# A change to a kernel

A Trainium2 kernel in raw Bass. Each change is traced through the code before it is run; then its result is given, and at the end why.

## The inputs

From the reference program:

~~~python
D_MODEL = 2048
BATCH = 1
SEQ = 256
DEPTH = 1
DEC_BATCH = 8
DEC_SEQ = 8
PAST_LEN = 2048
PAGE_SIZE = 128
A_WIDTH = D_MODEL // 4
A_GROUPS = 4
A_DIM = A_WIDTH // A_GROUPS
CHUNK = 128
B_WIDTH = D_MODEL // 2
B_HEAD_DIM = 64
B_HEADS = B_WIDTH // B_HEAD_DIM
M_WIDTH = D_MODEL // 4
M_HEADS = 4
M_HEAD_DIM = M_WIDTH // M_HEADS
N_MEM = 256
DILATIONS = ((128, 1), (512, 4), (2048, 16))
WINDOW_MAX = 2048
N_BUCKETS = 32
MAX_DISTANCE = 2048
N_GROUPS = 4
EXPERTS_PER_GROUP = 8
N_EXPERTS = N_GROUPS * EXPERTS_PER_GROUP
TOP_K = 2
EXPERT_FF = D_MODEL // 8
IN_COLS = 2 * A_WIDTH + 3 * B_WIDTH + M_WIDTH
EPS = 1e-6
kernel_name = "hybrid_gmlp_dilated_memory_hmoe_step"
_drawn_inputs = setup_inputs
def setup_inputs(seed: int = 0) -> dict:
    key = jax.random.key(seed)
    ks = jax.random.split(key, 32)
    f32 = jnp.float32
    def nrm(k, shape, scale=1.0):
        return jax.random.normal(k, shape, f32) * scale
    def gain(k, shape):
        return 1.0 + 0.01 * jax.random.normal(k, shape, f32)
    wb = min(WINDOW_MAX, PAST_LEN)
    dsc = D_MODEL ** -0.5
    return {
        "x_prompt": nrm(ks[0], (BATCH, SEQ, D_MODEL)),
        "x_sample": nrm(ks[1], (DEC_BATCH, DEC_SEQ, D_MODEL)),
        "mem_prompt": nrm(ks[2], (BATCH, N_MEM, D_MODEL)),
        "cache_win_k": nrm(ks[3], (DEPTH, DEC_BATCH, wb, B_HEADS, B_HEAD_DIM)),
        "cache_win_v": nrm(ks[4], (DEPTH, DEC_BATCH, wb, B_HEADS, B_HEAD_DIM)),
        "cache_mem_k": nrm(ks[5], (DEPTH, DEC_BATCH, N_MEM, M_HEADS, M_HEAD_DIM)),
        "cache_mem_v": nrm(ks[6], (DEPTH, DEC_BATCH, N_MEM, M_HEADS, M_HEAD_DIM)),
        "rel_bias": nrm(ks[7], (N_BUCKETS, B_HEADS), 0.2),
        "g_mix": gain(ks[8], (DEPTH, D_MODEL)),
        "w_in": nrm(ks[9], (DEPTH, D_MODEL, IN_COLS), dsc),
        "g_av": gain(ks[10], (DEPTH, A_GROUPS, A_DIM)),
        "w_s": nrm(ks[11], (DEPTH, A_GROUPS, CHUNK, CHUNK), CHUNK ** -0.5),
        "b_s": nrm(ks[12], (DEPTH, A_GROUPS, CHUNK), 0.1),
        "g_qb": gain(ks[13], (DEPTH, B_HEAD_DIM)),
        "g_kb": gain(ks[14], (DEPTH, B_HEAD_DIM)),
        "g_qm": gain(ks[15], (DEPTH, M_HEAD_DIM)),
        "g_km": gain(ks[16], (DEPTH, M_HEAD_DIM)),
        "g_mem": gain(ks[17], (DEPTH, D_MODEL)),
        "w_mem_kv": nrm(ks[18], (DEPTH, D_MODEL, 2 * M_WIDTH), dsc),
        "w_out": nrm(ks[19], (DEPTH, D_MODEL, D_MODEL), dsc),
        "g_ffn": gain(ks[20], (DEPTH, D_MODEL)),
        "w_router_group": nrm(ks[21], (DEPTH, D_MODEL, N_GROUPS), dsc),
        "w_router_expert": nrm(ks[22], (DEPTH, N_GROUPS, D_MODEL, EXPERTS_PER_GROUP), dsc),
        "w_gate": nrm(ks[23], (DEPTH, N_EXPERTS, D_MODEL, EXPERT_FF), dsc),
        "w_up": nrm(ks[24], (DEPTH, N_EXPERTS, D_MODEL, EXPERT_FF), dsc),
        "w_down": nrm(ks[25], (DEPTH, N_EXPERTS, EXPERT_FF, D_MODEL), EXPERT_FF ** -0.5),
    }
def setup_inputs(seed=0):
    import zlib
    import numpy as np
    out = dict(_drawn_inputs(seed))
    spreads = {}
    factors = {'g_mix': 3.21,
     'g_av': 4.063,
     'g_qb': 8.0,
     'g_kb': 5.852,
     'g_qm': 8.0,
     'g_km': 5.476,
     'g_mem': 5.628}
    for name, (base, spread) in spreads.items():
        noise = np.random.default_rng([zlib.crc32(name.encode()), seed]).standard_normal(out[name].shape)
        drawn = base * np.exp(spread * noise) if base else spread * noise
        out[name] = __import__('jax').numpy.asarray(drawn.astype(out[name].dtype))
    for name, factor in factors.items():
        out[name] = (out[name] * factor).astype(out[name].dtype)
    return out
~~~

## The kernel

This version passes the check below. Parts that the changes do not touch are left out, as marked.

~~~python
import math
from contextlib import ExitStack
import numpy as np
import concourse.bass as bass
from concourse import mybir
F32 = mybir.dt.float32
U32 = mybir.dt.uint32
I32 = mybir.dt.int32
ALU = mybir.AluOpType
ACT = mybir.ActivationFunctionType
X = mybir.AxisListType.X
ds = bass.ds
P = 128
D = 2048
KT = D // P
NPROMPT, NBATCH, NQ = 256, 8, 8
NSAMPLE = NBATCH * NQ
NT = NPROMPT + NSAMPLE
ROWS = [(0, 128), (128, 128), (256, 64)]
H, DH = 16, 64
HP = H // 2
G, DG = 4, 128
NMEM = 256
PAST = 2048
EPS = 1e-6
NEG = -1e30
COLS = 512
QTR = 4
K4 = KT // QTR
SLOTS_W = 3
HALF = COLS // 2
NCHUNK = 9
X_V, X_QM, X_VA, X_U = (2, 5), 6, 7, 8
HOME = (0, 1, 2, 0, 1, 3, 0, 1, 2)
Z_QK, Z_KQ, Z_V, Z_QM, Z_VA, Z_U = 0, 1, (2, 3), 0, 1, 2
H2 = HP // 2
UNITS_M, UNITS_X = 4 * QTR, NCHUNK * QTR * 3
# ... lines 38 to 48 stand in the diff
    for n, at in enumerate(START):
        if at <= s < at + 7:
            return n, s - at
    return None, None
KEYS_A, KEYS_B = 512, 768
KEYS = KEYS_A + KEYS_B
VT = KEYS // P
NKEY = KEYS + NSAMPLE
DIST0 = PAST + NQ - 1
TABLE = 2560
NEXP, NGRP, EPG, FF = 32, 4, 8, 256
# ... lines 60 to 62 left out
NTHR = NT // SLOTS - 1
NMORE = (2 * NT - 1) // (SLOTS + 1)
# ... lines 65 to 70 left out
for _n, _w in (("ident", 128), ("gx", 16), ("flip", 128), ("ones", 128), ("ltri", 128), ("iota", 64),
               ("gmix", 16), ("gmem", 16), ("bs", 4), ("bss", 4), ("gff", 16), ("wr", KT * 36), ("wst", 4 * 128), ("wsbd", 4 * 64),
# ... lines 73 to 78 left out
GV = {"qb": (0, 64), "kb": (64, 64), "qm": (128, 128), "km": (256, 128), "av": (384, 512)}
class Steps:
    def __init__(self, eng, sem):
        self.eng, self.sem, self.base, self.n = eng, sem, 0, 0
    def __call__(self, ins):
        self.n += 1
        ins.then_inc(self.sem, 1)
        self.eng.wait_ge(self.sem, self.base + self.n)
def hybrid_step(nc, x_rows, mem_rows, x_t, mem_t, w_proj, w_o, kc, vc, mkc, mvc, cst_d, gv_d,
                relb_d, onehot_d, w_gu, w_dn, mst_d, o_y, o_k, o_v, o_va, o_mk, o_mv,
                bias_d, bias_q_d):
    with ExitStack() as ctx:
        def sb(name, shape, dt=F32):
            return ctx.enter_context(nc.sbuf_tensor(name, shape, dt))
        def sem(name):
            return ctx.enter_context(nc.semaphore(name))
# ... lines 95 to 101 left out
        def c(name, rows=P):
            a, w = CST[name]
            return cst[0:rows, a:a + w]
# ... lines 105 to 113 left out
        wr = c("wr").rearrange("p (k n) -> p k n", k=KT)
        wst = c("wst").rearrange("p (g n) -> p g n", g=G)
        wsbd = c("wsbd").rearrange("p (g n) -> p g n", g=G)
        A_W, A_T = 0, SLOTS_W * K4 * COLS
        A_KV = A_T + 4 * 2 * HALF
        A_XT = A_KV + 10240
        A_QT = A_XT + KT * NT
        A_KT = A_QT + H2 * NT
        A_MV = A_KT + H2 * NT
        A_Y = 27648
        A_H = A_Y + KT * NT
# ... lines 125 to 179 left out
        once_loaded = {u: sem(f"once_loaded{u}") for u in once}
# ... lines 181 to 189 left out
        n2T = area(A_N2T, 2, 4, NT)
        lgT = area(A_N2T + 8 * NT, 3 * P)[0:36, :]
        assert A_N2T + 8 * NT + 3 * P <= A_Y
        squares = area(A_S + D, COLS)
# ... lines 194 to 201 left out
        xgT = field(cst, done + 6 * P, 2, KT, SLOTS)
        pw = field(cst, done + 6 * P + 1024, 3, P)
        pwT = field(cst, done + 6 * P + 1024, NT)
# ... lines 205 to 255 left out
        s_gain, s_cst, s_gv, s_relb = sem("s_gain"), sem("s_cst"), sem("s_gv"), sem("s_relb")
        s_xst = [sem(f"s_xst{i}") for i in range(2)]
        s_memt = [sem(f"s_memt{q}") for q in range(QTR)]
        s_xt = [sem(f"s_xt{q}") for q in range(QTR)]
        w_loaded = [sem(f"w_loaded{i}") for i in range(SLOTS_W)]
        w_first = [sem(f"w_first{k}") for k in range(K4)]
        m_first = [sem(f"m_first{k}") for k in range(K4)]
        unit_done, z_ready = sem("unit_done"), sem("z_ready")
        w_mixed, mix_used, first_copied, products_added = sem("w_mixed"), sem("mix_used"), sem("first_copied"), sem("products_added")
        mem_mixed, x_mixed, y_mixed = sem("mem_mixed"), sem("x_mixed"), sem("y_mixed")
        dv, po = sem("dv"), sem("po")
        dset, mem_scaled, xt_scaled, sumsq, ms_ready, rs_ready = sem("dset"), sem("mem_scaled"), sem("xt_scaled"), sem("sumsq"), sem("ms_ready"), sem("rs_ready")
# ... lines 268 to 273 stand in the diff
        st_v = [sem(f"st_v{f}") for f in range(2)]
        sc_read, srec, route_d, route_e = (sem(n) for n in (
            "sc_read", "srec", "route_d", "route_e"))
        sc_mm, mx_ready, exp_done, p_ready, pt_mm, pt_ready, pv_mm, y_used = (sem(n) for n in (
            "sc_mm", "mx_ready", "exp_done", "p_ready", "pt_mm", "pt_ready", "pv_mm", "y_used"))
        gate_mm, gated, gate_tr, gate_y = sem("gate_mm"), sem("gated"), sem("gate_tr"), sem("gate_y")
        pad_ready, msc_mm, mmx, mexp, mpt_mm, mpt_ready, mpv_mm, m_masked, mfold_mm, my_ready = (sem(n) for n in (
            "pad_ready", "msc_mm", "mmx", "mexp", "mpt_mm", "mpt_ready", "mpv_mm", "m_masked", "mfold_mm", "my_ready"))
        kv_loaded = [sem(f"kv_loaded{i}") for i in range(3)]
        qpad_ready, s_mm, s_used, smx, sexp, spt_mm, spt_ready, spv_mm, s_masked, fold_mm, y_copied = (sem(n) for n in (
            "qpad_ready", "s_mm", "s_used", "smx", "sexp", "spt_mm", "spt_ready", "spv_mm", "s_masked", "fold_mm", "y_copied"))
        x_again, h_ready = sem("x_again"), sem("h_ready")
        wr_ready, n2_tr, n2T_ready, logits, routed, mst_loaded = (sem(n) for n in (
            "wr_ready", "n2_tr", "n2T_ready", "logits", "routed", "mst_loaded"))
        xg_turned, lgT_mm, lgT_ready, onehots, ranks, blocks_ready = (sem(n) for n in (
            "xg_turned", "lgT_mm", "lgT_ready", "onehots", "ranks", "blocks_ready"))
        ring_loaded = [sem(f"ring_loaded{k}") for k in range(RING)]
        p_made, xg_mm, xgT_ready, piece_used, gu_copied, ht_mm, silu_done, act_ready, ye_copied = (sem(n) for n in (
            "p_made", "xg_mm", "xgT_ready", "piece_used", "gu_copied", "ht_mm", "silu_done", "act_ready", "ye_copied"))
        pw_made, pwt_mm, pwt_ready, comb_mm, scaled = (sem(n) for n in (
            "pw_made", "pwt_mm", "pwt_ready", "comb_mm", "scaled"))
        added = [sem(f"added{t}") for t in range(3)]
# ... lines 296 to 311 left out
        def mixed_unit(i):
            return 2 * i + 2 if i < 2 * QTR else UNITS_M + 3 * (i - 2 * QTR) + 2
        def w_blocks(i):
            v = wring[:, i % SLOTS_W].rearrange("p (a b) n -> p a b n", b=2)
            return v[:, :, 0, 0:HALF], v[:, :, 0, HALF:COLS], v[:, :, 1, 0:HALF], v[:, :, 1, HALF:COLS]
# ... lines 317 to 321 left out
        def _(sp):
            gains, after = CST["gmix"][0], CST["bs"][0]
            def weights(i):
                if i < 2 * QTR + NCHUNK * QTR:
                    src = w_proj[i // QTR, i % QTR]
                else:
                    o = i - 2 * QTR - NCHUNK * QTR
                    src = w_o[o // QTR, (o + 1) % QTR if o < QTR else o % QTR]
                sp.dma_start(wring[:, i % SLOTS_W], src).then_inc(w_loaded[i % SLOTS_W], 16)
# ... lines 331 to 341 left out
            sp.wait_ge(unit_done, 2)
# ... lines 343 to 348 left out
            sp.wait_ge(unit_done, 4)
            weights(4)
            x_columns(0)
            sp.wait_ge(unit_done, 6)
# ... lines 353 to 362 left out
            sp.wait_ge(unit_done, 8)
# ... lines 364 to 367 left out
            for i in (7, 8, 9, 10):
                sp.wait_ge(unit_done, 2 * (i - 2))
                weights(i)
                if i == 7:
                    sp.dma_start(gv[:, :], gv_d.partition_broadcast(P)).then_inc(s_gv, 16)
# ... lines 373 to 382 left out
            def keys(n, j):
                if n:
                    sp.wait_ge(spv_mm, 3 * n - 2 + j)
                a = HP * sum(KEYS_P[:j])
                sp.dma_start(kp[j], kc[n, :, a:a + HP * KEYS_P[j]]).then_inc(kv_loaded[j], 16)
# ... lines 388 to 391 left out
            for s in range(UNITS_X):
                if s % 3 == 2:
                    sp.wait_ge(unit_done, UNITS_M + s + 1)
                    weights(11 + s // 3)
                if s == 5:
                    sp.wait_ge(tab_out, 16)
                    window_bias(0)
                    window_bias(1)
# ... lines 400 to 409 stand in the diff
                if n is not None and i >= 4 and n + 1 < NUNIT:
                    keys(n + 1, i - 4)
                for p, at in enumerate(PAIR_AT[:-2]):
                    if s == at + 2:
                        window_bias(p + 2)
                if s == START[3] + 3:
                    sp.wait_ge(s_used, 12)
# ... lines 417 to 429 left out
            sp.wait_ge(unit_done, UNITS_M + UNITS_X + 3)
            weights(47)
            sp.wait_ge(gate_y, G)
# ... lines 433 to 436 left out
            sp.wait_ge(y_used, HP + G)
            for n, (r0, m) in enumerate(ROWS):
                sp.dma_start(hres[0:m, n], x_rows[r0:r0 + m, :]).then_inc(x_again, 16)
            sp.dma_start(mst, mst_d).then_inc(mst_loaded, 16)
            def piece(u, e):
                loaded = once_loaded[u] if u in once else ring_loaded[slot(u)]
                if u % 3 < 2:
                    h = KT // 2 * (u % 3)
                    sp.dma_start(gate_up(u), w_gu[e, :, h:h + KT // 2]).then_inc(loaded, 16)
                else:
                    sp.dma_start(down(u), w_dn[e]).then_inc(loaded, 16)
            for o in range(1, 13):
                sp.wait_ge(unit_done, UNITS_M + UNITS_X + 3 * (o + 1))
# ... lines 450 to 456 left out
            sp.wait_ge(unit_done, UNITS_M + UNITS_X + 45)
            piece(4, 1)
            sp.wait_ge(unit_done, UNITS_M + UNITS_X + 48)
# ... lines 460 to 466 left out
            def pieces(i, count):
                for j in range(count):
# ... lines 469 to 472 left out
                    if u % 3 < 2:
                        h = KT // 2 * (u % 3)
                        sp.dma_start(area(A_R[slot(u)], KT // 2, 2 * FF), w_gu[ds(e, 1), :, h:h + KT // 2]).then_inc(ring_loaded[slot(u)], 16)
# ... lines 476 to 482 left out
            for t, (r0, m) in enumerate(ROWS):
# ... lines 484 to 491 left out
        def _(pe):
            mm, tr = nc.tensor.matmul, nc.tensor.transpose
            def unit(i, bank, t, src, kq, first, final):
# ... lines 495 to 500 left out
                last.then_inc(unit_done, 1)
            def small_unit(i, bank, col, src, kq, first, final):
# ... lines 503 to 509 left out
                last.then_inc(unit_done, 1)
# ... lines 511 to 515 left out
            def plain_products(i, v, src, kq, mix, first, final):
                b11, _, b21, b22 = w_blocks(i)
# ... lines 518 to 525 left out
                product(v, 3, [mix[3][:, n] for _, _, n in pairs], b22, first, True, final).then_inc(unit_done, 1)
            def mixed_products(i, v, src, kq, mix, first, final):
# ... lines 528 to 530 left out
                product(v, 5, [mix[0][:, n] for _, n in pairs], wmix[:, 0], first, False, final).then_inc(mix_used, 1)
                pe.wait_ge(w_mixed, m + 2)
                product(v, 7, [mix[2][:, n] for _, n in pairs], wmix[:, 2], first, True, final).then_inc(mix_used, 1)
                pe.wait_ge(w_mixed, m + 3)
                product(v, 6, [mix[1][:, n] for _, n in pairs], wmix[:, 1], first, False, final).then_inc(mix_used, 1)
# ... lines 536 to 540 left out
                product(v, 4, [src[:, o, tokens[1]] for o, _ in pairs], wmix[:, 3], first, True, final).then_inc(unit_done, 1)
            for k in range(K4):
                pe.wait_ge(w_first[k], 16)
                pe.wait_ge(mem_scaled, k + 1)
                for t in range(2):
                    last = mm(ps[:, t, :], memT[:, k, t * P:(t + 1) * P], wring[:, 0, k, :], start=k == 0, stop=False)
                    if k == K4 - 1:
                        last.then_inc(unit_done, 1)
# ... lines 549 to 568 left out
            def turn(n):
# ... lines 570 to 577 left out
                if n >= 2:
                    pe.wait_ge(tr_used, n - 1)
                for t, (r0, m) in enumerate(ROWS[:2] if kind == 0 else ROWS):
                    if kind == 0:
                        src = mk[:, t, w * P:(w + 1) * P]
                    else:
                        src = z[0:m, (Z_QK, Z_KQ, Z_QK, Z_KQ, Z_QM)[kind - 1], t, w * P:(w + 1) * P]
                    if kind in (1, 3) and m == P:
                        last = mm(ps[:, 3 + n % 2, r0:r0 + m], src, c("flip"), start=True, stop=True)
                    else:
                        last = tr(ps[:, 3 + n % 2, r0:r0 + m], src, ident[0:m, 0:m])
                last.then_inc(tr_done, 1)
            def pair_scores(p):
                pe.wait_ge(tr_used, 12 if p < 4 else 20)
# ... lines 592 to 618 left out
            def mhead_scores(g):
                if g == 0:
                    pe.wait_ge(tr_used, 24)
# ... lines 622 to 633 left out
            def mhead_values(g):
                pe.wait_ge(pt_ready, H + g + 1)
                pt = sc_p[g % 3]
                mm(ps[:, 4, 0:256], mv[:, 0, g * DG:(g + 1) * DG], pt[:, 0:256], start=True, stop=False)
                mm(ps[:, 4, 0:256], mv[:, 1, g * DG:(g + 1) * DG], pt[:, 256:512], start=False, stop=True).then_inc(pv_mm, 1)
            def qk(n, j):
                w = KEYS_P[j]
# ... lines 641 to 651 stand in the diff
                        last = mm(ps[32 * g:32 * g + 32, 6, 0:w], qpad[:, e * 128 + 32 * g:e * 128 + 32 * g + 32],
                                  kp[j][:, e, :], start=half == 0, stop=half == 1)
                if j == 2:
                    for half in range(2):
                        for g in range(4):
                            e = 2 * g + half
                            last = mm(ps[32 * g:32 * g + 32, 6, w:w + NSAMPLE], qpad[:, e * 128 + 32 * g:e * 128 + 32 * g + 32],
                                      kT[:, e % 4, NPROMPT:NT], start=half == 0, stop=half == 1)
# ... lines 660 to 687 left out
            def memory_scores(r):
# ... lines 689 to 691 left out
                for h in range(G):
# ... lines 693 to 710 left out
            def memory_fold(r):
                pe.wait_ge(m_masked, r + 1)
                for h in range(G):
                    last = mm(ps[:, 5, 32 * h:32 * h + 32], y_m[:, h * 128:(h + 1) * 128], c("msel"), start=True, stop=True)
                last.then_inc(mfold_mm, 1)
            def gate_products(g):
                if g == 0:
                    pe.wait_ge(normed, 7)
                    pe.wait_ge(sc_read, H + G)
                    pe.wait_ge(pt_ready, H + G)
                    pe.wait_ge(y_used, HP + G)
# ... lines 722 to 728 left out
            def gate_turn(g):
                pe.wait_ge(gated, g + 1)
                for t, (r0, m) in enumerate(ROWS):
                    last = tr(ps[:, 3 + g, r0:r0 + m], z[0:m, Z_U, t, g * DG:(g + 1) * DG], ident[0:m, 0:m])
                last.then_inc(gate_tr, 1)
# ... lines 734 to 800 left out
            def route_sums(ch, a, b):
                pe.wait_ge(wr_ready, 1)
                pe.wait_ge(n2T_ready, 3 * ch + (3 if b == NT else 2))
# ... lines 804 to 807 left out
            def out_chunk(ch):
                for q in range(QTR):
                    i = 2 * QTR + NCHUNK * QTR + ch * QTR + q
                    kq = (q + 1) % QTR if ch == 0 else q
                    if ch == 0 and q == QTR - 1:
                        pe.wait_ge(gate_y, G)
# ... lines 814 to 839 left out
            route_sums(3, NPROMPT, NT).then_inc(lgT_mm, 1)
            pe.wait_ge(lgT_ready, 1)
            pe.wait_ge(dset, 3)
# ... lines 843 to 926 left out
        def _(act):
# ... lines 928 to 940 left out
            act.wait_ge(dset, 1)
            for n, (m, col) in enumerate(tiles):
# ... lines 943 to 945 left out
            for t in range(2):
                act.wait_ge(unit_done, 6 + t + 1)
                nc.scalar.activation(mk[:, t], ps[:, t, :], ACT.Copy, scale=st_rs[:, NORM_MEM + t:NORM_MEM + t + 1]).then_inc(z_ready, 1)
            def first_product(v, last_unit, out):
                act.wait_ge(unit_done, last_unit)
                r = regions(v)[0]
                copy(out[:, 0:4:3], psum[:, r:r + 1].to_broadcast([P, 2, HALF])).then_inc(first_copied, 1)
            first_product(0, UNITS_M - 1, quarters(mv))
# ... lines 954 to 956 left out
            def evict(ch):
# ... lines 958 to 963 left out
                for j in range(2):
                    last = nc.scalar.activation(z[0:64, HOME[ch], 2, HALF * j:HALF * j + HALF], ps[64 * j:64 * j + 64, 7, HALF:COLS], f,
                                                scale=st_rs[64 * j:64 * j + 64, NORM_X + 2:NORM_X + 3])
                last.then_inc(z_ready, 1)
            def evict_first(ch):
# ... lines 969 to 976 left out
                first_product(1 + ch, UNITS_M + 12 * ch + 10, quarters(z[:, HOME[ch], 0:2]))
            def turned(n):
# ... lines 979 to 987 left out
                copy(dst, ps[:, 3 + n % 2, 0:NMEM if kind == 0 else NT]).then_inc(tr_used, 1)
# ... lines 989 to 1005 left out
            def sample_turned(n, j):
                if n and j == 0:
                    act.wait_ge(spv_mm, 3 * n)
                act.wait_ge(spt_mm, 3 * n + j + 1)
                if j < 2:
                    copy(pt_s[:, 4 * j:4 * j + 4], ps[:, 6, :].rearrange("p (t n) -> p t n", t=4)).then_inc(spt_ready, 1)
                else:
                    copy(pt_s[:, 8:10], ps[:, 6, 0:256].rearrange("p (t n) -> p t n", t=2))
                    copy(pt_s[0:64, 10], ps[0:64, 6, 256:384]).then_inc(spt_ready, 1)
            def memory_exp(r):
                act.wait_ge(mmx, r + 1)
                nc.scalar.activation(p_m[:, r], ps[:, 6, 0:256], ACT.Exp, bias=st_m[:, 6 + r:7 + r], scale=S_MEM,
                                     accum_out=st_l[:, 6 + r:7 + r]).then_inc(mexp, 1)
            def memory_copy(r):
                act.wait_ge(mpt_mm, r + 1)
                copy(pt_m[:, r], ps[:, 6, 0:256].rearrange("p (t n) -> p t n", t=2)).then_inc(mpt_ready, 1)
            for s in range(UNITS_X):
                if s % 12 == 10:
# ... lines 1024 to 1029 stand in the diff
                        head_exp(2 * p + 1)
# ... lines 1031 to 1041 stand in the diff
                    memory_copy((s - MEM_AT) // 2)
                for p, at in enumerate(PAIR_AT):
                    if s == at + 2:
                        head_turned(2 * p)
                        head_turned(2 * p + 1)
                for g, at in enumerate(MHEAD_AT):
                    if s == at + 1:
                        head_turned(H + g)
                for k, at in enumerate(TURN_AT):
                    if s == at:
                        turned(k)
            for g in range(G):
                act.wait_ge(gate_tr, g + 1)
                copy(yT[:, g, :], ps[:, 3 + g, 0:NT]).then_inc(gate_y, 1)
            def square(ch, t):
# ... lines 1057 to 1059 left out
                nc.scalar.activation(squares[0:m, :], hres[0:m, t, ch * COLS:(ch + 1) * COLS], ACT.Square,
# ... lines 1061 to 1066 left out
            for ch in range(3):
                first_product(10 + ch, UNITS_M + UNITS_X + 12 * ch + 10, fresh)
# ... lines 1069 to 1079 left out
            copy(lgT[:, 0:NT], ps[0:36, 6, 0:NT]).then_inc(lgT_ready, 1)
# ... lines 1081 to 1083 left out
            def experts(i, first):
                for s in range(BODY):
# ... lines 1086 to 1095 left out
                    if b == BATCH - 1:
                        act.wait_ge(pwt_mm, i * 2 + (s // BATCH + 1))
                        copy(pwT, ps[:, 2, 0:NT]).then_inc(pwt_ready, 1)
# ... lines 1099 to 1105 left out
        def _(dve):
            link = Steps(dve, dv)
            V = nc.vector
            V.memset(stat[:, :], 1.0).then_inc(dset, 1)
            V.memset(bias_s[:, PAST:PAST + 120], NEG).then_inc(dset, 1)
            link(V.memset(qpad, 0.0))
            dve.wait_ge(s_gain, 16)
            for k in range(K4):
                dve.wait_ge(m_first[k], 16)
                V.tensor_tensor(memT[:, k], memT[:, k], c("gmem")[:, k:k + 1].to_broadcast([P, NMEM]), ALU.mult).then_inc(mem_scaled, 1)
            for q in range(1, QTR):
                dve.wait_ge(s_memt[q], 16)
                part = memT[:, q * K4:(q + 1) * K4]
                V.tensor_tensor(part, part, c("gmem")[:, q * K4:(q + 1) * K4].unsqueeze(2).to_broadcast([P, K4, NMEM]),
                                ALU.mult).then_inc(mem_scaled, 1)
            def mix_tokens(src, mix, q, ready):
                v = src[:, q * K4:(q + 1) * K4].rearrange("p (a b) n -> p a b n", b=2)
# ... lines 1123 to 1138 left out
            def mix_second(i):
                m, u = 4 * (i - 4), 3 * (i - 5)
                b11, b12, b21, b22 = w_blocks(i)
                if m:
                    dve.wait_ge(mix_used, u + 3)
                dve.wait_ge(w_mixed, m + 1)
                V.tensor_tensor(wmix[:, 1], b22, wmix[:, 0], ALU.subtract).then_inc(w_mixed, 1)
                if m:
                    dve.wait_ge(unit_done, mixed_unit(i - 1))
                dve.wait_ge(w_mixed, m + 3)
                V.tensor_tensor(wmix[:, 3], b21, wmix[:, 1], ALU.subtract).then_inc(w_mixed, 1)
            def mix_weights(i):
                mix_first(i)
                mix_second(i)
            def add_products(v, out):
# ... lines 1154 to 1158 left out
                V.tensor_tensor(out[:, 1:3], out[:, 3:4].to_broadcast([P, 2, HALF]), psum[:, r[4]:r[6] + 1:r[6] - r[4]], ALU.add).then_inc(products_added, 1)
                dve.wait_ge(products_added, 4 * v + 2)
                V.tensor_tensor(out[:, 1:4:2], out[:, 1:3], psum[:, r[2]:r[4] + 1:r[4] - r[2]], ALU.add).then_inc(products_added, 1)
            def add_fourth(v, out):
                dve.wait_ge(products_added, 4 * v + 3)
                dve.wait_ge(unit_done, mixed_unit(4 * v + 7) + (v > 0))
# ... lines 1165 to 1173 left out
            def x_quarter(q):
                dve.wait_ge(s_xt[q], 16)
                part = xT[:, q * K4:(q + 1) * K4]
                V.tensor_tensor(part, part, c("gmix")[:, q * K4:(q + 1) * K4].unsqueeze(2).to_broadcast([P, K4, NT]),
                                ALU.mult).then_inc(xt_scaled, 1)
# ... lines 1179 to 1186 left out
            V.tensor_scalar(stat[:, 0:5], stat[:, 0:5], 1.0 / D, EPS, ALU.mult, ALU.add).then_inc(ms_ready, 1)
# ... lines 1188 to 1193 left out
            norms = [(mk, 8, DG, "km", z[:, 3, 0:2], 4),
# ... lines 1195 to 1199 left out
                     (z[:, Z_VA], 12, DG, "av", z[:, 2], 4 + 24)]
            def squares_of(k):
                src, groups, e, _, scratch, need = norms[k]
                if k == 1:
                    dve.wait_ge(po, 2)
                if k == 5:
                    dve.wait_ge(st_v[0], 32)
# ... lines 1207 to 1227 stand in the diff
                        gb = gv[:, at:at + width].rearrange("p (h e) -> p h e", e=e)
                    else:
                        gb = gv[:, at:at + width].unsqueeze(1).to_broadcast([P, hh, e])
                    last = V.tensor_tensor(v, v, gb, ALU.mult)
                last.then_inc(normed, 1)
            def head_max(h):
                b, w0, w = place(h)
# ... lines 1235 to 1237 left out
                if h < H:
# ... lines 1239 to 1241 left out
                    V.scalar_tensor_tensor(sc_p[b][:, 0:128], ps[:, 3 + b, 0:128], S_WIN, bias[:, 128:256], ALU.mult, ALU.add)
                    last = V.scalar_tensor_tensor(sc_p[b][:, 128:384], ps[:, 3 + b, 128:384], S_WIN, bias, ALU.mult, ALU.add)
                else:
                    last = V.tensor_scalar(sc_p[b][:, :], ps[:, 3, :], S_MEM, None, ALU.mult)
# ... lines 1246 to 1249 left out
            def head_share(h):
# ... lines 1251 to 1253 left out
                V.tensor_scalar(sc_p[b][:, 0:w0], sc_p[b][:, 0:w0], st_r[:, 2 * b:2 * b + 1], None, ALU.mult)
                V.tensor_scalar(sc_p[b][:, w0:w], sc_p[b][:, w0:w], st_r[:, 2 * b + 1:2 * b + 2], None, ALU.mult).then_inc(p_ready, 1)
# ... lines 1256 to 1259 left out
            def pad_q(n):
                f, p = n // 4, n % 4
                dve.wait_ge(tr_used, 16 if f else 8)
# ... lines 1263 to 1270 left out
            def soften(n, j):
# ... lines 1272 to 1279 left out
                if j == 0:
                    last = V.scalar_tensor_tensor(sc_s[:, 0:512], ps[:, 6, :], S_WIN, bias_s[:, 1536:2048], ALU.mult, ALU.add)
                if j == 1:
                    last = V.scalar_tensor_tensor(sc_s[:, 512:1024].rearrange("p (m s) -> p m s", s=8), ps[:, 6, :].rearrange("p (m s) -> p m s", s=8),
                                                  S_WIN, bB[:, 0:64], ALU.mult, ALU.add)
                if j == 2:
                    V.scalar_tensor_tensor(sc_s[:, 1024:1280].rearrange("p (m s) -> p m s", s=8), ps[:, 6, 0:256].rearrange("p (m s) -> p m s", s=8),
                                           S_WIN, bB[:, 64:96], ALU.mult, ALU.add)
                    for k in range(2):
                        rows, at = slice(64 * k, 64 * k + 64), PAST + 56 - 8 * (2 * (n % 4) + k)
                        last = V.scalar_tensor_tensor(sc_s[rows, 1280:1344], ps[rows, 6, 256:320], S_WIN, bias_s[rows, at:at + NSAMPLE],
                                                      ALU.mult, ALU.add)
# ... lines 1292 to 1302 left out
            def sample_mask(n):
                dve.wait_ge(srec, n + 1)
                dve.wait_ge(spv_mm, 3 * n + 3)
                V.scalar_tensor_tensor(y_s, ps[:, 5, 0:256], st_r[:, 10:11], c("wmask"), ALU.mult, ALU.mult).then_inc(s_masked, 1)
# ... lines 1307 to 1314 left out
            def memory_pad(r):
                if r:
                    dve.wait_ge(msc_mm, r)
                else:
                    dve.wait_ge(tr_used, 24)
# ... lines 1320 to 1324 left out
            def memory_max(r):
                dve.wait_ge(msc_mm, r + 1)
                link(V.tensor_reduce(st_m[:, 8 + r:9 + r], ps[:, 6, 0:256], X, ALU.max))
                V.tensor_scalar(st_m[:, 6 + r:7 + r], st_m[:, 8 + r:9 + r], -S_MEM, None, ALU.mult).then_inc(mmx, 1)
            def memory_mask(r):
# ... lines 1330 to 1332 left out
                V.scalar_tensor_tensor(y_m, ps[:, 5, :], st_r[:, 6 + r:7 + r], c("mmask"), ALU.mult, ALU.mult).then_inc(m_masked, 1)
# ... lines 1334 to 1337 left out
            def gate(g):
                cols = slice(g * DG, (g + 1) * DG)
                dve.wait_ge(gate_mm, g + 1)
                V.scalar_tensor_tensor(z[:, Z_U, 0:2, cols], ps[:, 3 + g, 0:256].rearrange("p (t n) -> p t n", t=2),
                                       c("bs")[:, g:g + 1], z[:, Z_U, 0:2, cols], ALU.add, ALU.mult)
                V.scalar_tensor_tensor(z[0:64, Z_U, 2, cols], ps[0:64, 3 + g, 256:384],
                                       c("bss", 64)[:, g:g + 1], z[0:64, Z_U, 2, cols], ALU.add, ALU.mult).then_inc(gated, 1)
            dve.wait_ge(s_cst, 32)
            for s in range(UNITS_X):
                n, i = sample_step(s)
# ... lines 1348 to 1351 left out
                for p, at in enumerate(PAIR_AT):
# ... lines 1353 to 1355 left out
                for g, at in enumerate(MHEAD_AT):
                    if s == at + 1:
                        head_share(H + g)
                if n is not None and i == 3:
                    sample_rec(n)
                for p, at in enumerate(PAIR_AT):
# ... lines 1362 to 1364 left out
                for g, at in enumerate(MHEAD_AT):
                    if s == at:
                        head_max(H + g)
                if n is not None and i <= 2:
                    soften(n, i)
                if n is not None and i == 6:
# ... lines 1371 to 1382 left out
                if s == MEM_AT + 4:
                    memory_mask(1)
                if s == MEM_AT + 5:
                    memory_out(1)
                for p, at in enumerate(PAIR_AT):
                    if s == at + 3:
                        head_out(p)
# ... lines 1390 to 1398 stand in the diff
                if s == MEM_AT - 1:
                    memory_pad(0)
                if s in (99, 101, 103):
                    dve.wait_ge(y_used, HP + G if s == 103 else HP)
                    if s == 99:
                        dve.wait_ge(msc_mm, 2)
                        dve.wait_ge(spv_mm, 24)
# ... lines 1406 to 1422 stand in the diff
                    if ch == 0 and q == 2:
                        dve.wait_ge(gate_y, G)
                        mix_tokens(yT, y_mix, 0, y_mixed)
                    if q == QTR - 1:
# ... lines 1427 to 1432 stand in the diff
                for t in range(2):
                    hh = hres[:, t, ch * COLS:(ch + 1) * COLS]
                    V.tensor_tensor(hh, hh, fresh[:, 2 * t:2 * t + 2].rearrange("p a n -> p (a n)"), ALU.add).then_inc(h_ready, 1)
                dve.wait_ge(unit_done, UNITS_M + UNITS_X + 12 * ch + 12)
                for j in range(2):
                    hh = hres[0:64, 2, ch * COLS + HALF * j:ch * COLS + HALF * j + HALF]
                    last = V.tensor_tensor(hh, ps[64 * j:64 * j + 64, 7, HALF:COLS], hh, ALU.add)
                last.then_inc(h_ready, 1)
            for t, (_, m) in enumerate(ROWS):
                dve.wait_ge(unit_done, UNITS_M + UNITS_X + 36 + 9 + t + 1)
                for j in range(P // m):
                    w = COLS * m // P
                    hh = hres[0:m, t, 3 * COLS + w * j:3 * COLS + w * j + w]
                    last = V.tensor_tensor(hh, ps[m * j:m * j + m, 3 + t, 0:w], hh, ALU.add)
# ... lines 1447 to 1449 left out
            V.tensor_scalar(st_h, st_h, 1.0 / D, EPS, ALU.mult, ALU.add).then_inc(ms_ready, 1)
# ... lines 1451 to 1467 left out
            link(V.tensor_tensor(goh, iota[:, 0:4].unsqueeze(1).to_broadcast([P, 3, 4]), grp.to_broadcast([P, 3, 4]), ALU.not_equal))
            link(V.scalar_tensor_tensor(prod, goh.unsqueeze(3).to_broadcast([P, 3, 4, 8]), -3e38,
                                        lg[:, :, 4:36].rearrange("p t (g e) -> p t g e", g=4), ALU.mult, ALU.add))
# ... lines 1471 to 1476 left out
            for m, ts in ((P, slice(0, 2)), (64, slice(2, 3))):
                last = V.tensor_copy(eid[0:m, :, ts], ti[0:m, ts, 0:2].rearrange("p t k -> p k t").unsqueeze(3))
            link(last)
            link(V.tensor_tensor(moh, iota[:, 0:32].unsqueeze(1).unsqueeze(1).to_broadcast([P, 2, 3, 32]),
                                 eid.to_broadcast([P, 2, 3, 32]), ALU.is_equal))
# ... lines 1482 to 1486 left out
            V.tensor_scalar(eid32, eid, float(SLOTS), 1.0, ALU.mult, ALU.add)
            def one_hots(a, b):
                w = b - a
                return V.tensor_tensor(own[:, :, :, a:b], iota1[:, a:b].unsqueeze(1).unsqueeze(1).to_broadcast([P, 2, 3, w]),
                                       sid.to_broadcast([P, 2, 3, w]), ALU.is_equal)
            def both(a, b):
                return V.tensor_tensor(pm[:, :, a:b], own[:, 0, :, a:b], own[:, 1, :, a:b], ALU.add)
            def scale_rows(a, b):
                return V.tensor_tensor(pm[:, :, a:b], pm[:, :, a:b], st_hr[:, 0:3].unsqueeze(2).to_broadcast([P, 3, b - a]), ALU.mult)
            def scale_columns(k):
                return V.tensor_tensor(xgT[:, k], xgT[:, k], c("gx").unsqueeze(2).to_broadcast([P, KT, SLOTS]), ALU.mult)
            dve.wait_ge(ranks, 1)
            link(V.tensor_tensor(pick, moh, ps[:, 3, 0:96].rearrange("p (t e) -> p t e", t=3).unsqueeze(1).to_broadcast([P, 2, 3, 32]), ALU.mult))
            link(V.tensor_reduce(rankf, pick, X, ALU.add))
            V.tensor_scalar(late, rankf, float(SLOTS), 4096.0, ALU.is_ge, ALU.mult)
# ... lines 1502 to 1508 left out
            link(V.tensor_tensor(geq, rankf.to_broadcast([P, 2, 3, NTHR]),
                                 thr.unsqueeze(1).unsqueeze(1).to_broadcast([P, 2, 3, NTHR]), ALU.is_ge))
            V.tensor_tensor(cmp, tot.unsqueeze(2).to_broadcast([P, 32, NTHR]), thr.unsqueeze(1).to_broadcast([P, 32, NTHR]), ALU.is_gt)
# ... lines 1512 to 1514 left out
            V.tensor_scalar(cntf[:, 0:1], incl[:, 31:32], 1.0 / BODY, NEXP // BODY - 1 + 0.5 - 0.5 / BODY, ALU.mult, ALU.add)
# ... lines 1516 to 1533 left out
            V.tensor_tensor(dd, w1p, st_hr[:, 0:3].unsqueeze(2), ALU.mult).then_inc(route_d, 1)
# ... lines 1535 to 1543 left out
            def experts(i, first, final):
                for s in range(BODY):
# ... lines 1546 to 1553 left out
                    V.tensor_tensor(actT, sg.rearrange("p (j n) -> p j n", j=2), ps[:, 2, 64:128].rearrange("p (j n) -> p j n", j=2),
                                    ALU.mult).then_inc(act_ready, 1)
                    if b == 1:
                        V.tensor_tensor(own, own, wk.to_broadcast([P, 2, 3, P]), ALU.mult).then_inc(scaled, 1)
# ... lines 1558 to 1592 left out
        def _(pool):
# ... lines 1594 to 1617 left out
            pool.wait_ge(unit_done, UNITS_M)
# ... lines 1619 to 1672 left out
def kernel(**inputs):
# ... lines 1674 to 1703 left out
    wr = np.concatenate([a["w_router_group"][0]] + [a["w_router_expert"][0, g] for g in range(NGRP)], axis=1)
# ... lines 1705 to 1725 left out
    scratch = {"bias_d": ((H, TABLE), F32), "bias_q_d": ((P, PAST + NQ), F32)}
# ... lines 1727 to 1743 left out
~~~

## The check

Each version is built for the chip and then run in the instruction-level simulator with its race detector on. The run must end, and the outputs must be finite and agree with the reference within bounds. A version can fail by a data race, a semaphore race, a deadlock, NaN or inf, wrong values, a read of memory that it has not written, or a refusal by the build. The simulator fills memory that was never written with NaN and refuses most reads of bytes that still belong to an earlier tile.

## Change 1, to the kernel above

~~~diff
--- before.py
+++ after.py
@@ -38,11 +38,11 @@
 NUNIT = NBATCH
 START = (34, 42, 50, 58, 66, 73, 80, 87)
 MEM_AT = 94
-GATE_AT = 101
+GATE_AT = 102
 PAIR_AT = (37, 41, 45, 49, 71, 75, 79, 83)
 MHEAD_AT = (92, 94, 96, 98)
 NORM_AT = (4, 13, 25, 49, 61, 85, 97)
-TURN_AT = [9, 10, 11, 12, 19, 20, 21, 22, 29, 30, 31, 32, 61, 61, 62, 62, 64, 64, 65, 65, 88, 89, 90, 91]
+TURN_AT = [10, 11, 12, 13, 19, 20, 21, 22, 30, 31, 32, 33, 61, 61, 62, 62, 66, 66, 67, 67, 90, 90, 91, 91]
 def place(h):
     return (h % 2, 128, 384) if h < H else ((h - H) % 3, 256, 512)
 def sample_step(s):
@@ -268,6 +268,7 @@
         tab_mm, tab_cp, tab_out, rows_out = sem("tab_mm"), sem("tab_cp"), sem("tab_out"), sem("rows_out")
         bs_loaded = [sem(f"bs_loaded{f}") for f in range(2)]
         bp_loaded = [sem(f"bp_loaded{i}") for i in range(2)]
+        squared, rooted = sem("squared"), sem("rooted")
         normed, tr_done, tr_used = sem("normed"), sem("tr_done"), sem("tr_used")
         st_mem, st_va, y_stored_out = (sem(n) for n in ("st_mem", "st_va", "y_stored_out"))
         st_k = [sem(f"st_k{f}") for f in range(2)]
@@ -400,10 +401,9 @@
                     sp.wait_ge(rows_out, 16 * NQ)
                     sp.wait_ge(dset, 2)
                     sample_bias(0)
+                if s in (8, 11, 14):
                     sp.wait_ge(sumsq, 5)
-                    sp.wait_ge(unit_done, UNITS_M)
-                    for j in range(3):
-                        keys(0, j)
+                    keys(0, s // 3 - 2)
                 n, i = sample_step(s)
                 if n is not None and i <= 2:
                     values(n, i)
@@ -641,11 +641,12 @@
                 pe.wait_ge(kv_loaded[j], 16 * (2 * n + 1))
                 if j == 0:
                     pe.wait_ge(qpad_ready, n + 1)
-                    pe.wait_ge(tr_used, 12 if n < 4 else 20)
                     if n:
                         pe.wait_ge(spt_ready, 3 * n)
                 else:
                     pe.wait_ge(s_used, 3 * n + j)
+                if j == 2:
+                    pe.wait_ge(tr_used, 12 if n < 4 else 20)
                 for half in range(2):
                     for g in range(4):
                         e = 2 * g + half
@@ -1024,6 +1025,9 @@
                     evict_first(s // 12)
                 if s % 12 == 11:
                     evict(s // 12)
+                n, i = sample_step(s)
+                if n is not None and 3 <= i <= 5:
+                    sample_turned(n, i - 3)
                 for p, at in enumerate(PAIR_AT):
                     if s == at:
                         head_exp(2 * p)
@@ -1031,11 +1035,8 @@
                 for g, at in enumerate(MHEAD_AT):
                     if s == at:
                         head_exp(H + g)
-                n, i = sample_step(s)
                 if n is not None and i == 2:
                     sample_exp(n)
-                if n is not None and 3 <= i <= 5:
-                    sample_turned(n, i - 3)
                 if s in (MEM_AT, MEM_AT + 2):
                     memory_exp((s - MEM_AT) // 2)
                 if s in (MEM_AT + 1, MEM_AT + 3):
@@ -1207,21 +1208,28 @@
                     dve.wait_ge(spv_mm, 12)
                     dve.wait_ge(pv_mm, 4)
                 dve.wait_ge(z_ready, need)
-                link(V.tensor_tensor(scratch, src, src, ALU.mult))
+                V.tensor_tensor(scratch, src, src, ALU.mult).then_inc(squared, 1)
+            def sums_of(k):
+                _, groups, e, _, scratch, _ = norms[k]
+                dve.wait_ge(squared, k + 1)
                 link(V.tensor_reduce(st_n[:, 0:groups], scratch.rearrange("p n (h e) -> p (n h) e", e=e), X, ALU.add))
                 V.tensor_scalar(st_n[:, 0:groups], st_n[:, 0:groups], 1.0 / e, EPS, ALU.mult, ALU.add).then_inc(ms_ready, 1)
                 state["n"] += 1
-            def normalise(k):
-                src, groups, e, gain, _, _ = norms[k]
-                at, width = GV[gain]
-                if k == 0:
-                    dve.wait_ge(s_gv, 16)
+            def scale_by_root(k):
+                src, groups, e, _, _, _ = norms[k]
                 dve.wait_ge(rs_ready, state["n"])
                 hh = COLS // e
                 for t in range(src.shape[1]):
                     v = src[:, t].rearrange("p (h e) -> p h e", e=e)
                     last = V.tensor_tensor(v, v, st_nr[:, t * hh:(t + 1) * hh].unsqueeze(2).to_broadcast([P, hh, e]), ALU.mult)
-                link(last)
+                last.then_inc(rooted, 1)
+            def scale_by_gain(k):
+                src, _, e, gain, _, _ = norms[k]
+                at, width = GV[gain]
+                hh = COLS // e
+                if k == 0:
+                    dve.wait_ge(s_gv, 16)
+                dve.wait_ge(rooted, k + 1)
                 for t in range(src.shape[1]):
                     v = src[:, t].rearrange("p (h e) -> p h e", e=e)
                     if width == COLS:
@@ -1390,9 +1398,6 @@
                 for g, at in enumerate(MHEAD_AT):
                     if s == at + 2:
                         head_out(HP + g)
-                for k, at in enumerate(NORM_AT):
-                    if s == at + 2:
-                        normalise(k)
                 for u in range(NUNIT):
                     if s == START[u] - 1:
                         pad_q(u)
@@ -1406,17 +1411,20 @@
                     mix_tokens(yT, y_mix, (s - 97) // 2, y_mixed)
                 if s % 3 == 1:
                     mix_first(9 + s // 3)
+                if s % 3 == 2:
+                    mix_second(9 + s // 3)
                 for k, at in enumerate(NORM_AT):
                     if s == at:
                         squares_of(k)
-                if s % 3 == 2:
-                    mix_second(9 + s // 3)
+                    if s == at + 1:
+                        sums_of(k)
+                    if s == at + 3:
+                        scale_by_root(k)
+                    if s == at + 4:
+                        scale_by_gain(k)
             dve.wait_ge(z_ready, 4 + 3 * NCHUNK)
             for g in range(G):
                 gate(g)
-            dve.wait_ge(gate_tr, G)
-            V.memset(lgT[:, NT:3 * P], 0.0).then_inc(dset, 1)
-            V.tensor_tensor(wr, wr, c("gff").unsqueeze(2).to_broadcast([P, KT, 36]), ALU.mult).then_inc(wr_ready, 1)
             for ch in range(3):
                 for q in range(QTR):
                     i = 2 * QTR + NCHUNK * QTR + ch * QTR + q
@@ -1427,6 +1435,10 @@
                         add_products(10 + ch, fresh)
                     if ch < 2 or q < QTR - 1:
                         mix_weights(i + 1)
+                    if ch == 0 and q == 2:
+                        dve.wait_ge(gate_tr, G)
+                        V.memset(lgT[:, NT:3 * P], 0.0).then_inc(dset, 1)
+                        V.tensor_tensor(wr, wr, c("gff").unsqueeze(2).to_broadcast([P, KT, 36]), ALU.mult).then_inc(wr_ready, 1)
                 add_fourth(10 + ch, fresh)
                 dve.wait_ge(x_again, 48)
                 dve.wait_ge(products_added, 4 * (11 + ch))
~~~

### Trace

1. The diff in order.
 - `GATE_AT` goes 101 to 102. `TURN_AT` moves turns of `mk`, `z` through banks 3 and 4.
 - New semaphores `squared` and `rooted`.
 - SP: `keys(0, j)` move from s = 5 to s = 8, 11, 14, and one `unit_done` wait is dropped.
 - PE `qk`: the `tr_used` wait moves from j = 0 to j = 2 (bank 6, `kT`, `kp`, `qpad`).
 - ACT: `sample_turned` moves ahead of `head_exp`.
 - DVE: each norm splits into `squares_of`, `sums_of`, `scale_by_root`, `scale_by_gain` at offsets 0, 1, 3, 4.
 - DVE: `mix_second` comes before the norm pieces.
 - DVE: the `lgT` memset (`dset`) and the `wr` scaling (`wr_ready`) move to output chunk 0, q = 2.

2. SP keys. `s // 3 - 2` gives 0, 1, 2 for s = 8, 11, 14. Does the dropped `unit_done, UNITS_M` leave memT readers unordered with the writes of `kp`? Each of these s has s % 3 == 2, so the loop top has just waited for `unit_done` at UNITS_M + 9, + 12 and + 15, which is stronger. `sumsq` 5 is still waited for. Each key piece is loaded once before `values(0, i)` from s = 34, so `kv_loaded[j]` is 16 at n = 0, as `16 * (2 * n + 1)` asks.

3. Norm pieces against each other. `squares_of` increments `squared`; `sums_of(k)` waits for k + 1. The reduce goes through `link` before the in-place `tensor_scalar`. `scale_by_root` increments `rooted` on its last instruction; `scale_by_gain` waits for k + 1. The Trainium skill says a same-engine read after a write on VectorE is unsafe without a semaphore; both new boundaries have one, and the queue is strict FIFO, so the last instruction stands for the earlier t. `state["n"]` rises in `sums_of`, before `scale_by_root` uses it. The closest norms are 9 steps apart (4 and 13), and the four pieces span 5, so `st_n` and `st_nr` never serve two norms at once.

4. Can scratch be overwritten between square and sum? Squares run at 4, 13, 25, 49, 61, 85, 97 and sums one step later. ACT fills `z` at s % 12 = 10 and 11. The last norm uses `z[:, 2]`, and chunk 8 has HOME 2, filled from s = 106. `first_product` there waits for UNITS_M + 106 units, and unit 105 needs mixed weights 43, which DVE makes at s = 103 and 104, after `sums_of(6)` at 98. The order holds. Scratch names of norms 1 to 5 are left out, but no z eviction falls between at and at + 1.

5. Turns against norms. Gains finish at s = 8, 17, 29, 53, 65, 89, 101.
 - Turns 0–3 at 10–13, 4–7 at 19–22, 8–11 at 30–33.
 - Turns 12–15 at 61 and 62, 16–19 at 66 and 67, 20–23 at 90 and 91.
 - Each set starts after its own gain, so a wait for `normed` in `turn` refers to earlier DVE work.

6. Two turns per step: can PE and ACT block? `turn(n)` waits for `tr_used` n - 1. Turn 21 at s = 90 needs 20, complete since s = 67. Turn 22 at 91 needs 21, which ACT gives at s = 90 after `sample_turned(7, 0)`, whose transposes PE issues by s = 90. Turn 23 needs 22, also from ACT's s = 90. At 66, turns 16 and 17 need 15 and 16, given at 62. At s = 11, `evict(0)` stands before `turned(1)`, but PE's turn 1 has no `tr_used` wait, and turn 2 comes at 12. There is no cycle.

7. Banks 3 and 4. The last window pair begins at 83 and its `head_out` is at 86; turns 20–23 come at 90 and 91. Pair 4 at 71 waits for `tr_used` 20, given at 67. `mhead_scores(0)` waits for 24, given at 91 as before. `memory_pad(0)` at 93 waits for 24 as well.

8. `qk`. j = 0 and 1 read only `qpad` and `kp`. `pad_q(0)` waits for `tr_used` 8 and `pad_q(4)`, at s = 65, for 16; both are given by 22 and 62. Only j = 2 reads `kT`, and it now waits for 12 or 20. For n = 4, START is 66, so j = 2 falls at 68, after ACT's turns at 66 and 67. Does j = 0 lose an order for bank 6? For n = 0, PE's `turn(11)` has already waited for `tr_used` 10, so only turns 10 and 11, in banks 3 and 4, were added by the old wait. For n ≥ 1, `spt_ready` 3n covers ACT's bank reads. The rewrite of `kT` by turns 16–19 comes two steps later than before, after unit 3's `qk` at 60.

9. ACT order. Where s is both a pair's `at` and i in 3..5: s = 37, 45, 71, 83 and 92. `sample_turned` needs PE transposes that depend on `sample_exp` from i = 2, an earlier step. Do those transposes stand behind something awaiting this step's `head_exp`? The printed consumers of it, `head_share` at s + 1 and `head_turned` at s + 2 (s + 1 for memory heads), lie later; PE's matching loop is left out. `pt_s` reuse keeps its `spv_mm` wait.

10. DVE order. `mix_second` waits for `w_mixed`, `mix_used` and `unit_done` of the preceding mixed weights, none depending on a norm piece of the same step. Moving it ahead lets PE proceed sooner, and the norm pieces of that step now stand behind its waits.

11. Output phase. At ch 0, q = 2, DVE already waits for `gate_y` G, which follows `gate_tr` G, so the moved wait adds no block. The memset touches columns NT to 3P; ACT later writes 0 to NT; PE waits for `dset` 3. `wr` is read only in `route_sums` after `wr_ready`, and that also needs `n2T_ready`, which rests on residual sums made after chunk 0. No reader stands before q = 2.

12. Gate. Norm 6 ends at 101 and `gate_products(0)` waits for `normed` 7; 102 is within 108 steps. The gate uses four separate banks, 3 + g. The dispatch on PE is left out; a stride of two per g would run past the loop, but nothing printed indicates one.

13. Weighing: no fault is established. The riskiest new access is `qk(4, 0)` and `qk(4, 1)` running while turns 16–19 rewrite `kT`; it is closed by `if j == 2: pe.wait_ge(tr_used, ...)`, because the other pieces do not read `kT`. What remains is the unseen PE dispatch. The forecast is a pass.

Verdict before the run: it passes the check (chance of passing: 83 in 100).

### Result

The version passed the check. It also gave the right result on a Trainium2 chip.

## Why change 1 passed

A near version deadlocked:

~~~text
DeadlockException: Deadlock detected!
simulate(): machine quiescent with 17 timeline(s) still parked — deadlock:
  Core 0: PE waits for ACT, ACT waits for PE.
  The program has branches, so an instruction said to be still to come may never run.
  Core 0: PE is stuck at I-2338 (EventSemaphore, just before kernel.py:652): tr_used (Sem156) is 16 and must be >= 20. ACT I-5606 (TensorCopy, kernel.py:988) would add 1, but ACT is stuck at it; 7 more instructions would add to it.
  Core 0: ACT is stuck at I-5606 (TensorCopy, kernel.py:988): tr_do
~~~

From that version to this one:

~~~diff
--- before.py
+++ after.py
@@ -642,9 +642,10 @@
                 if j == 0:
                     pe.wait_ge(qpad_ready, n + 1)
-                    pe.wait_ge(tr_used, 12 if n < 4 else 20)
                     if n:
                         pe.wait_ge(spt_ready, 3 * n)
                 else:
                     pe.wait_ge(s_used, 3 * n + j)
+                if j == 2:
+                    pe.wait_ge(tr_used, 12 if n < 4 else 20)
                 for half in range(2):
                     for g in range(4):
~~~

The place where it could most easily have broken is unit 4's start. `START` puts it at s = 66, while the new `TURN_AT` puts turns 16 and 17 at 66 and turns 18 and 19 at 67. Only after all four has ACT raised `tr_used` to 20.

In the near version `qk(4, 0)`, at s = 66, carried `pe.wait_ge(tr_used, 12 if n < 4 else 20)`. PE held there with `tr_used` at 16, the count left by turns 0 to 15. ACT was stuck at the copy of `turned`, the `copy(dst, ...)` that adds to `tr_used`. The message is cut off at `tr_do`; likely that is `tr_done` for turn 16. One stuck copy and "7 more instructions" make the eight turns 16 to 23. Turns 18 and 19 belong to the next step, so PE could not reach the work it awaited.

With `if j == 2:` the wait for 20 falls at s = 68, behind those turns. It is also late enough for the data: j = 0 and 1 read `qpad` and `kp[j]`, and only j = 2 reads `kT`.

The deciding rule comes from the code and the message: an in-order stream must not wait for a count whose producing work it issues later. PE's dispatch within a step is left out.

The trace in hindsight. The forecast was right. Step 8 decided it: "j = 2 falls at 68, after ACT's turns at 66 and 67", and only j = 2 reads `kT`. It treated the moved wait as protection of `kT`; neither it nor step 6 said that the old position would deadlock.

Step 4 is false in "unit 105 needs mixed weights 43": `first_product` waits for UNITS_M + 106, while `mixed_unit(43)` is UNITS_M + 107, so those weights serve a later unit. The order still holds through mixed weights 42, made at s = 100 and 101, after `sums_of(6)` at 98.

Step 9 is false in "a pair's `at`" for s = 92: 92 stands in `MHEAD_AT`; the pairs' cases are 37, 45, 71 and 83. It is also false in "The printed consumers of it, `head_share` at s + 1" for pairs: only the memory heads' call is printed.

Left-out lines carried part of steps 4 (scratch of norms 1 to 5), 9 and 12 (PE dispatch). The pass settles those doubts for ordering and values.

To carry over. When producing steps such as `TURN_AT` move later, find every wait on their semaphore in the same engine's stream and check that it comes after the last producing step it counts; if it does not, check which sub-step first reads the data.
